# A change to a kernel

A Trainium2 kernel in raw Bass. Each change is traced through the code before it is run; then its result is given, and at the end why.

## The inputs

From the reference program:

~~~python
D_MODEL = 1024
BATCH = 1
SEQ = 2048
DEPTH = 1
DEC_BATCH = 8
DEC_SEQ = 1
PAST_LEN = 16384
PAGE_SIZE = 128
MIX_W = D_MODEL
H_A = D_MODEL // 256
DK = 128
DV = 128
W_A = H_A * DV
QKV_DIM = 2 * H_A * DK + H_A * DV
CONV_W = 4
DN_CHUNK = 64
W_B = MIX_W - W_A
H_B = 4
DH_B = W_B // H_B
GM_CHUNK = 128
D_FF = 4 * D_MODEL
OFF_G = QKV_DIM
OFF_A = OFF_G + W_A
OFF_B = OFF_A + H_A
OFF_U = OFF_B + H_A
OFF_V = OFF_U + W_B
PROJ_DIM = OFF_V + W_B
EPS = 1e-6
kernel_name = "hymba_gdn_gmlp_decode_step"
_drawn_inputs = setup_inputs
def setup_inputs(seed: int = 0) -> dict:
    key = jax.random.key(seed)
    ks = jax.random.split(key, 20)
    f32 = jnp.float32
    def nrm(k, shape, scale):
        return jax.random.normal(k, shape, f32) * scale
    dt = jnp.exp(jax.random.uniform(ks[8], (DEPTH, H_A), f32, math.log(1e-3), math.log(1e-1)))
    return {
        'x_prompt': nrm(ks[0], (BATCH, SEQ, D_MODEL), 1.0),
        'x_sample': nrm(ks[1], (DEC_BATCH, DEC_SEQ, D_MODEL), 1.0),
        'state_delta': nrm(ks[2], (DEPTH, DEC_BATCH, H_A, DK, DV), 0.05),
        'state_conv': nrm(ks[3], (DEPTH, DEC_BATCH, CONV_W - 1, QKV_DIM), 1.0),
        'norm_mix_g': 1.0 + nrm(ks[4], (DEPTH, D_MODEL), 0.05),
        'w_in': nrm(ks[5], (DEPTH, D_MODEL, PROJ_DIM), D_MODEL ** -0.5),
        'conv_w': nrm(ks[6], (DEPTH, CONV_W, QKV_DIM), CONV_W ** -0.5),
        'A_log': jnp.log(jax.random.uniform(ks[7], (DEPTH, H_A), f32, 1.0, 16.0)),
        'dt_bias': dt + jnp.log(-jnp.expm1(-dt)),
        'o_norm_g': 1.0 + nrm(ks[9], (DEPTH, DV), 0.05),
        'v_norm_g': 1.0 + nrm(ks[10], (DEPTH, W_B), 0.05),
        'w_s': nrm(ks[11], (DEPTH, H_B, GM_CHUNK, GM_CHUNK), GM_CHUNK ** -0.5),
        'b_s': 1.0 + nrm(ks[12], (DEPTH, H_B, GM_CHUNK), 0.1),
        'w_o': nrm(ks[13], (DEPTH, MIX_W, D_MODEL), MIX_W ** -0.5),
        'norm_ffn_g': 1.0 + nrm(ks[14], (DEPTH, D_MODEL), 0.05),
        'w_up': nrm(ks[15], (DEPTH, D_MODEL, D_FF), D_MODEL ** -0.5),
        'w_down': nrm(ks[16], (DEPTH, D_FF, D_MODEL), D_FF ** -0.5),
        'norm_f_g': 1.0 + nrm(ks[17], (D_MODEL,), 0.05),
    }
def setup_inputs(seed=0):
    import zlib
    import numpy as np
    out = dict(_drawn_inputs(seed))
    spreads = {}
    factors = {'o_norm_g': 3.177}
    for name, (base, spread) in spreads.items():
        noise = np.random.default_rng([zlib.crc32(name.encode()), seed]).standard_normal(out[name].shape)
        drawn = base * np.exp(spread * noise) if base else spread * noise
        out[name] = __import__('jax').numpy.asarray(drawn.astype(out[name].dtype))
    for name, factor in factors.items():
        out[name] = (out[name] * factor).astype(out[name].dtype)
    return out
~~~

## The kernel

This version passes the check below. Parts that the changes do not touch are left out, as marked.

~~~python
from contextlib import ExitStack
import concourse.bass as bass
from concourse import mybir
F32 = mybir.dt.float32
F32R = mybir.dt.float32r
I32 = mybir.dt.int32
ALU = mybir.AluOpType
ACT = mybir.ActivationFunctionType
AX = mybir.AxisListType
P = 128
D = 1024
KT = D // P
# ... lines 13 to 51 left out
def rsqrt(eng, sem, base, r, m, tmp, fused=False):
# ... lines 53 to 59 left out
    for _ in range(3):
# ... lines 61 to 81 left out
        self.ss, self.ms, self.rt, self.rs = (st.sb(tag + n, [P, cols]) for n in ("ss", "ms", "rt", "rs"))
        self.squared, self.ms_made, self.refined = c.sem(tag + "squared"), c.sem(tag + "ms_made"), c.sem(tag + "refined")
    def square(self, act, m, col, src, r=P):
        wait(act, self.squared, m)
        act.activation(self.junk[0:r, :], src, ACT.Square, accum_out=self.ss[0:r, col:col + 1]).then_inc(self.squared, 1)
    def scales(self, eng, pair, col, n=2, r=P):
        eng.wait_ge(self.squared, pair * 2 + n)
        cols = slice(col, col + n)
        eng.tensor_scalar(self.ms[0:r, cols], self.ss[0:r, cols], 1.0 / D, EPS, ALU.mult, ALU.add).then_inc(self.ms_made, 1)
        eng.wait_ge(self.ms_made, pair + 1)
        rsqrt(eng, self.refined, pair * RSQRT_STEPS, self.rs[0:r, cols], self.ms[0:r, cols], self.rt[0:r, cols])
    def scaled(self, eng, pair, col, out, src, gain, r=P):
        eng.wait_ge(self.refined, (pair + 1) * RSQRT_STEPS)
        return eng.scalar_tensor_tensor(out=out, in0=src, scalar=self.rs[0:r, col:col + 1], in1=gain[0:r, :],
                                        op0=ALU.mult, op1=ALU.mult)
class Shared:
    pass
class Stage:
    def __init__(self, nc, stack):
        self.nc, self.stack = nc, stack
    def sb(self, name, shape, dt=F32):
        return self.stack.enter_context(self.nc.sbuf_tensor(name, shape, dt))
IDENT_MADE = 2
def identity(c, pool, made):
    pool.memset(c.ident[:], 0.0).then_inc(made, 1)
    pool.wait_ge(made, 1)
    pool.affine_select(out=c.ident[:], in_=c.ident[:], compare_op=ALU.not_equal, fill=1.0, base=0,
                       pattern=[[-1, P]], channel_multiplier=1).then_inc(made, 1)
CONST_MADE = IDENT_MADE + 2
def constants(c, pool, made):
    n = IDENT_MADE
    def did(ins):
        nonlocal n
        n += 1
        ins.then_inc(made, 1)
        pool.wait_ge(made, n)
    did(pool.memset(c.ones[:], 1.0))
    did(pool.affine_select(out=c.upto[:], in_=c.ones[:], compare_op=ALU.is_ge, fill=0.0, base=0,
                           pattern=[[1, P]], channel_multiplier=-1))
def softplus_gates(c, st, ab_tok, rows, cols, a_log, dtb, g, beta, tag):
    sb, sem = st.sb, c.sem
    shape = [rows, cols, H]
    x, ax, e, l1, eb, nea, eb1 = (sb(tag + n, shape if n != "nea" else [rows, H])
                                  for n in ("x", "ax", "e", "l1", "eb", "nea", "eb1"))
    own_d, own_a = Own(sem(tag + "dve")), Own(sem(tag + "act"))
    x_made, e_made, logs, g_made = sem(tag + "x_made"), sem(tag + "e_made"), sem(tag + "logs"), sem(tag + "g_made")
    def act(eng):
        eng.activation(nea[:], a_log, ACT.Exp).then_inc(e_made, 1)
        eng.wait_ge(x_made, 1)
        own_a.did(eng, eng.activation(e[:], ax[:], ACT.Exp, scale=-1.0))
        eng.activation(eb[:], ab_tok[:, :, H:2 * H], ACT.Exp, scale=-1.0).then_inc(e_made, 1)
        eng.activation(l1[:], e[:], ACT.Ln, bias=1.0).then_inc(logs, 1)
    def dve(eng):
        bc = lambda ap: ap.unsqueeze(1).to_broadcast(shape)
        own_d.did(eng, eng.tensor_tensor(x[:], ab_tok[:, :, 0:H], bc(dtb), ALU.add))
        own_d.did(eng, eng.tensor_scalar(ax[:], x[:], -1.0, None, ALU.mult))
        eng.tensor_tensor(ax[:], ax[:], x[:], ALU.max).then_inc(x_made, 1)
        own_d.did(eng, eng.tensor_scalar(x[:], x[:], 0.0, None, ALU.max))
        eng.wait_ge(e_made, 2)
        own_d.did(eng, eng.tensor_scalar(eb1[:], eb[:], 1.0, None, ALU.add))
        own_d.did(eng, eng.reciprocal(beta, eb1[:]))
        eng.wait_ge(logs, 1)
        own_d.did(eng, eng.tensor_tensor(x[:], x[:], l1[:], ALU.add))
        own_d.did(eng, eng.tensor_tensor(x[:], x[:], bc(nea[:]), ALU.mult))
        eng.tensor_scalar(g, x[:], -1.0, None, ALU.mult).then_inc(g_made, 1)
    return act, dve, g_made
NB5 = 5
AB = 32 + 2 * H
WB = 412
HALF = P // 2
NEVER = 1000.0
EARLY_ROWS = 48
TILES = [None] + [*range(4, 8), *range(0, 4), *range(8, 12), *range(20, 24), *range(12, 16), *range(16, 20)]
NT = len(TILES)
GATES_DONE = TILES.index(NCONV + H - 1)
KEYS_AT = {**{6 + n: [n] for n in range(7)}, **{13 + n: [7 + 2 * n, 8 + 2 * n] for n in range(4)}, 17: [15]}
LAST_KEYS = 17
ROWS = [*range(8), None, *range(8, 16)]
NORM_GROUPS = [[0], [1], [2, 3], [4, 5], [6, 7], [8], [9, 10], [11, 12], [13, 14], [15, 16]]
PRODUCTS_AFTER = {4: [(0, 0)], 5: [(1, 0)], 7: [(0, 1)], 9: [(1, 1)], 11: [(0, 2)], 12: [(1, 2)], 14: [(0, 3)],
# ... lines 162 to 167 stand in the diff
    return "ab" if f is None else "conv" if f < NCONV else "gate" if f < NCONV + H else "plain"
def steps_at():
    total = sum((HALF - 1 - j) * j for j in range(1, HALF - 1))
    tiles = range(LAST_KEYS + 1, NT)
    out, done, j = {t: [] for t in tiles}, 0, 1
    for n, t in enumerate(tiles):
        while j < HALF - 1 and (done < total * (n + 1) / len(tiles) or t == NT - 1):
            out[t].append(j)
            done += (HALF - 1 - j) * j
            j += 1
    return out
STEPS_AT = steps_at()
def gates(c, io, st, bank, const_made):
    nc, sem = c.nc, c.sem
    al = st.sb("al_b", [P, H])
    dtb = st.sb("dtb_b", [P, H])
    ab_turned, sums, sums_copied, loaded = sem("ab_turned"), sem("sums"), sem("sums_copied"), sem("al_loaded")
    g_turned, gT_made, g_stored = sem("g_turned"), sem("gT_made"), sem("g_stored")
    ab_tok = bank[0][:, 0:(NCH + 1) * 8].rearrange("p (c q) -> p c q", q=8)
    ga = c.ga
    g_flat = st.sb("g_flat", [P, NCH + 1, H])
    dif = st.sb("g_dif", [P, NCH, H])
    gT = st.sb("gT", [NCH * H, P])
    own = Own(sem("gates_dve"))
    ga_exp = sem("ga_exp")
    act_g, dve_g, g_made = softplus_gates(c, st, ab_tok, P, NCH + 1, al[:], dtb[:], g_flat[:], ga[:, :, 1, :], "gp_")
    by_chunk = lambda ap: ap.rearrange("p (c h) -> p c h", h=H)
    upto, total = by_chunk(bank[1][:, 0:NCH * H]), by_chunk(bank[1][:, NCH * H:2 * NCH * H])
    flat = g_flat[:, 0:NCH, :].rearrange("p c h -> p (c h)")
    s_wide = c.ab_room[:, 1024:1024 + 2 * H * NS]
    s_exp, s_wide_made, s_ready, s_copied = sem("gs_exp"), sem("gs_wide_made"), sem("gs_ready"), sem("gs_copied")
    def sp(eng, step):
        if step == 1:
            eng.dma_start(al[:], io["A_log"][0:1, :].to_broadcast([P, H])).then_inc(loaded, 16)
            eng.dma_start(dtb[:], io["dt_bias"][0:1, :].to_broadcast([P, H])).then_inc(loaded, 16)
        else:
            eng.wait_ge(gT_made, 1)
            eng.dma_start(io["g_dram"], gT[:]).then_inc(g_stored, 16)
            eng.wait_ge(g_stored, 16)
    def pe(eng, step):
        if step == 1:
            for t in range(NCH):
                eng.matmul(bank[0][:, t * 8:(t + 1) * 8], c.ab[:, t * P:(t + 1) * P], c.both[:], start=True, stop=True)
            eng.matmul(bank[0][:, NCH * 8:(NCH + 1) * 8], c.ab[:, TW - P:TW], c.both[:], start=True, stop=True).then_inc(ab_turned, 1)
        elif step == 2:
            eng.wait_ge(g_made, 1)
            eng.wait_ge(const_made, CONST_MADE)
            eng.matmul(bank[1][:, 0:NCH * H], c.upto[:], flat, start=True, stop=True).then_inc(sums, 1)
            eng.matmul(bank[1][:, NCH * H:2 * NCH * H], c.ones[:], flat, start=True, stop=True).then_inc(sums, 1)
        else:
            eng.wait_ge(sums_copied, 1)
            eng.transpose(bank[0][0:NCH * H, 2 * P:3 * P], flat, c.ident[:]).then_inc(g_turned, 1)
            eng.wait_ge(s_wide_made, 2)
            eng.matmul(bank[1][:, 2 * P:2 * P + 2 * H * NS], c.ones[:], s_wide, start=True, stop=True).then_inc(s_ready, 1)
    def act(eng, step):
        if step == 1:
            eng.wait_ge(loaded, 32)
            eng.wait_ge(ab_turned, 1)
            act_g(eng)
        elif step == 2:
            eng.wait_ge(sums, 2)
            eng.activation(ga[:, 0:NCH, 3, :], upto, ACT.Exp).then_inc(ga_exp, 1)
            eng.activation(ga[:, 0:NCH, 5, :], total, ACT.Exp).then_inc(ga_exp, 1)
            eng.wait_ge(g_made, 1)
            eng.activation(ga[:, NCH, 3, :], g_flat[:, NCH, :], ACT.Exp).then_inc(s_exp, 1)
            eng.wait_ge(sums_copied, 1)
            eng.activation(ga[:, 0:NCH, 4, :], dif[:], ACT.Exp).then_inc(ga_exp, 1)
        else:
            eng.wait_ge(g_turned, 1)
            eng.activation(gT[:], bank[0][0:NCH * H, 2 * P:3 * P], ACT.Copy).then_inc(gT_made, 1)
            eng.wait_ge(s_ready, 1)
            eng.activation(c.s_gates[:], bank[1][:, 2 * P:2 * P + 2 * H * NS], ACT.Copy).then_inc(s_copied, 1)
    def dve(eng, step):
        if step == 1:
            eng.wait_ge(loaded, 32)
            eng.wait_ge(ab_turned, 1)
            dve_g(eng)
            eng.wait_ge(g_made, 1)
            own.did(eng, eng.tensor_copy(ga[:, :, 0, :], g_flat[:]))
        else:
# ... lines 248 to 253 left out
            for n, kind in enumerate((3, 1)):
                wide = s_wide[:, n * H * NS:(n + 1) * H * NS].rearrange("p (h b) -> p h b", h=H)
                eng.tensor_tensor(wide, along(ga[:, NCH, kind, :], NS), across(c.ident[:, P - NS:P]), ALU.mult).then_inc(s_wide_made, 1)
    return sp, pe, act, dve, ga_exp
class Keys:
    def __init__(self, c, io, room, bank, ga_exp):
        self.c, self.io, self.bank, self.ga_exp = c, io, bank, ga_exp
# ... lines 261 to 310 left out
    def scale(self, dve, n):
        c, s, nm, bank = self.c, self.s, self.nm[n % 2], self.bank[n % 2]
        dve.wait_ge(s["kk_ready"], n + 1)
        wait(dve, s[f"n_stored{n % 2}"], 48 * (n // 2))
        dve.tensor_tensor(heads(nm), heads(bank[:, :]), across(c.ident[:]), ALU.mult).then_inc(s["diag_made"], 1)
# ... lines 316 to 350 left out
def project(c, io, stack):
    nc, sem, psum = c.nc, c.sem, c.psum
# ... lines 353 to 368 left out
    c.both = sb("ab_both", [AB, 2 * H])
# ... lines 370 to 384 left out
    p_ready = sem("p_ready")
# ... lines 386 to 393 left out
    n_banks = (psum[4], psum[5], psum[6])
    g_sp, g_pe, g_act, g_dve, ga_exp = gates(c, io, st, (psum[5], psum[6]), const_made)
    keys = Keys(c, io, room, (psum[5], psum[6]), ga_exp)
    def width(t):
        return 2 * H if TILES[t] is None else P
    def blocks():
        out = []
        for g in range(NB5):
            cols = slice(g * WB, min((g + 1) * WB, TW))
            out.append((g, cols, psum[g][:, 0:cols.stop - cols.start]))
# ... lines 404 to 410 left out
    with nc.Block() as block:
        @block.sync
        def _(eng):
# ... lines 414 to 472 left out
        def _(eng):
# ... lines 474 to 484 left out
        def _(eng):
# ... lines 486 to 500 left out
            def split_hi(t):
# ... lines 502 to 507 left out
                if t == 0:
                    eng.wait_ge(const_made, IDENT_MADE)
                    eng.activation(w_hi[0][:, :, m:AB - m], across(c.ident[:, 0:AB - 4 * H], KT), ACT.Copy, scale=0.0)
                eng.activation(w_hi[t % 2][:, :, 0:m], w_raw[:, t % 2, :, 0:m], ACT.Copy).then_inc(whi_made, 1)
            def copy_ab(g):
                cols = blocks()[g][1]
                eng.wait_ge(ab_ready, g + 1)
                eng.activation(c.ab[:, cols], psum[7][0:AB, 0:cols.stop - cols.start], ACT.Copy).then_inc(ab_free, 1)
# ... lines 516 to 560 left out
        def _(eng):
# ... lines 562 to 572 left out
                    eng.tensor_tensor(h_lo[:, 4 * half:4 * half + 4, cols_of(i)], heads(n_banks[n % 3][:, 0:4 * r]),
                                      h_hi[:, 4 * half:4 * half + 4, cols_of(i)].bitcast(F32), ALU.subtract).then_inc(lo_made, 1)
            def split_lo(t):
                eng.wait_ge(whi_made, t + 1)
                m = width(t)
                low = w_hi[0][:, :, AB - m:AB] if t == 0 else w_lo[t % 2][:, :, 0:m]
                eng.tensor_tensor(low, w_raw[:, t % 2, :, 0:m], w_hi[t % 2][:, :, 0:m].bitcast(F32),
                                  ALU.subtract).then_inc(wlo_made, 1)
            def convolve_sample():
                did = lambda ins: s_own.did(eng, ins)
                out = c.s_qkv[:].rearrange("p (f b) -> p f b", f=NCONV)
                part = c.ab_room[:, 1152:1152 + NCONV * NS].rearrange("p (f b) -> p f b", f=NCONV)
                old = c.taps[:, :, 0:24].rearrange("p f (b j) -> p f b j", j=3)
                tap = lambda j: c.taps[:, :, 24 + j:25 + j].to_broadcast([P, NCONV, NS])
                eng.wait_ge(bank_free, NCONV * NB5)
                did(eng.tensor_tensor(out, old[:, :, :, 0], tap(0), ALU.mult))
                for j in (1, 2):
                    did(eng.tensor_tensor(part, old[:, :, :, j], tap(j), ALU.mult))
                    did(eng.tensor_tensor(out, out, part, ALU.add))
                did(eng.tensor_tensor(part, c.p_s[:, 0:NCONV, :], tap(3), ALU.mult))
                eng.tensor_tensor(out, out, part, ALU.add).then_inc(s_conv_made, 1)
            def convolve(t, f):
                tap = lambda j: c.taps[:, f, 24 + j:25 + j]
                eng.wait_ge(bank_free, t * NB5)
                wait(eng, y_stored, (t - 1) * 16)
                eng.tensor_scalar(y[:], line[:, 0:T], tap(0), None, ALU.mult).then_inc(conv, 1)
                for j in range(1, 4):
                    eng.wait_ge(conv, (t - 1) * 3 + j)
                    ins = eng.scalar_tensor_tensor(out=y[:], in0=line[:, j:j + T], scalar=tap(j), in1=y[:],
                                                   op0=ALU.mult, op1=ALU.add)
                    if j == 3:
                        ins.then_inc(conv_made, 1)
                    else:
                        ins.then_inc(conv, 1)
                eng.tensor_copy(c.tail[:, f:f + 1, :], line[:, T:T + 3].unsqueeze(1)).then_inc(tail_made, 1)
            eng.memset(c.x_s_room[:], 0.0).then_inc(xs_zeroed, 1)
            eng.wait_ge(const_made, IDENT_MADE)
            eng.tensor_tensor(c.both[:], c.ident[0:AB, 0:2 * H], c.ident[0:AB, AB - 2 * H:AB], ALU.add).then_inc(both_made, 1)
            eng.wait_ge(gain_loaded, 16)
            for i in range(2):
                col = slice(i, i + 1)
                eng.wait_ge(squared, i + 1)
                eng.tensor_scalar(ms[:, col], ss[:, col], 1.0 / D, EPS, ALU.mult, ALU.add).then_inc(first_ms_made, 1)
                eng.wait_ge(first_ms_made, i + 1)
                dve_rsqrt(eng, first_refined, i * DVE_RSQRT_STEPS, rs[:, col], ms[:, col], rt[:, col])
                normalise(i)
            for i in range(len(ROWS)):
                if 2 <= i + 1 < len(ROWS):
                    normalise(i + 1)
                cut_lo(i)
                if i in SPLIT_AFTER:
                    split_lo(SPLIT_AFTER[i])
                if i == 3:
                    eng.wait_ge(cw_turned, 1)
                    eng.tensor_copy(c.taps[:], psum[7][:, 0:NCONV * 28].rearrange("p (f r) -> p f r", r=28)).then_inc(taps_made, 1)
            eng.memset(line[:, 0:3], 0.0).then_inc(tail_made, 1)
            for t in range(1, NT):
                if t + 1 < NT:
                    split_lo(t + 1)
                if t in (2, 3):
                    g_dve(eng, t - 1)
                if t == 1:
                    eng.wait_ge(taps_made, 1)
                if kind_of(t) == "conv":
                    convolve(t, TILES[t])
                for n in KEYS_AT.get(t, []):
                    keys.scale(eng, n)
                if t == NCONV + 1:
                    convolve_sample()
                for j in STEPS_AT.get(t, []):
                    keys.eliminate(eng, j)
        @block.tensor
        def _(eng):
            def turn(i):
                r = rows_of(i)
                eng.wait_ge(xn_made, i + 1)
                for half in range(2):
                    n = 2 * i + half
                    wait(eng, lo_made, n - 2)
                    for q in range(4):
# ... lines 653 to 658 stand in the diff
                    wait(eng, ab_free, g)
                    bank = psum[7][0:AB, 0:cols.stop - cols.start]
                    for k in range(KT):
                        both = lambda: eng.matmul(bank, w_hi[0][:, k, 0:AB], h_hi[:, k, cols], start=k == 0, stop=k == KT - 1,
                                                  skip_group_check=True)
                        high = lambda: eng.matmul(bank[0:m, :], w_hi[0][:, k, 0:m], h_lo[:, k, cols], start=False, stop=False,
                                                  skip_group_check=True)
                        if k == 0:
                            both()
                            last = high()
                        else:
                            high()
                            last = both()
                    last.then_inc(ab_ready, 1)
                    return
                else:
                    wait(eng, bank_free, (t - 2) * NB5 + g + 1)
                    bank = blocks()[g][2]
                three_pass(eng, bank, [(w_hi[s][:, k, 0:m], w_lo[s][:, k, 0:m], h_hi[:, k, cols], h_lo[:, k, cols])
                                       for k in range(KT)]).then_inc(p_ready, 1)
            eng.wait_ge(const_made, IDENT_MADE)
# ... lines 680 to 685 stand in the diff
                        last = eng.transpose(psum[7][:, f * 28:(f + 1) * 28], cw_in[:, f * P:(f + 1) * P], c.ident[cw_rows, cw_rows])
                    last.then_inc(cw_turned, 1)
                for t, g in PRODUCTS_AFTER.get(i, []):
                    eng.wait_ge(wlo_made, t + 1)
                    if (t, g) == (0, 0):
                        eng.wait_ge(taps_made, 1)
                    eng.wait_ge(lo_made, 2 * (READY_AT[g] + 1))
                    product(t, g)
            for t in range(2, NT):
                eng.wait_ge(wlo_made, t + 1)
                for g in range(NB5):
                    product(t, g)
                    if t == 2 and g == 0:
                        eng.wait_ge(ab_free, NB5)
                        g_pe(eng, 1)
                if t in (2, 3):
# ... lines 702 to 707 stand in the diff
    gains_loaded = sem("gains_loaded")
    def sp(eng):
        eng.dma_start(c.o_gain[:], io["o_norm_g"][0:1, :].to_broadcast([P, P])).then_inc(gains_loaded, 16)
        eng.dma_start(c.v_gain[:], io["v_norm_g"][0:1, :].to_broadcast([P, HW])).then_inc(gains_loaded, 16)
        eng.dma_start(ws, io["w_s"][0].rearrange("h i j -> i h j")).then_inc(loaded, 16)
        eng.dma_start(c.b_row[:], io["b_s"].rearrange("a h i -> a (h i)").to_broadcast([P, HW])).then_inc(loaded, 16)
    def pool(eng):
        eng.wait_ge(loaded, 32)
        eng.affine_select(out=ws, in_=ws, compare_op=ALU.is_ge, fill=0.0, base=0,
                          pattern=[[0, H], [-1, P]], channel_multiplier=1).then_inc(masked, 1)
    def pe(eng):
        eng.wait_ge(masked, 1)
        for h in range(H):
            last = eng.transpose(head(psum[0], h), ws[:, h, :], c.ident[:])
        last.then_inc(turned, 1)
    def dve(eng):
        eng.wait_ge(turned, 1)
        eng.tensor_copy(c.wsT[:], psum[0][:, :]).then_inc(copied, 1)
    return sp, pool, pe, dve, copied, gains_loaded
NHB = H * NS
UNITS_S = NHB // 4
class SampleRows:
    def __init__(self, c, io, st):
        self.c, self.io = c, io
        sb, sem = st.sb, c.sem
        names = """states_loaded squared prod_made sums_ready raw_turned raw_copied raw_stored rs_made kq_made qkd_made
            vb_made rows_turned rows_copied kv_ready delta_made o_made o_squared o_summed delta_copied oms_made
            g_made oT_zeroed oa_made ob_made hi_made lo_made y_ready low_moved y_added dmask_made outer_ready updated state_stored""".split()
        self.s = {n: sem("s_" + n) for n in names}
        self.own, self.own_a = Own(sem("s_dve")), Own(sem("s_act"))
        self.rsqrt = sem("s_rsqrt")
        self.states = [c.ab_room[:, 0:NHB // 2 * P].rearrange("p (n v) -> p n v", v=P), sb("s_states", [P, NHB // 2, P])[:, :, :]]
        self.sq, self.ms, self.rt, self.rs = (sb("s_" + n, [P, 3 * NHB]) for n in ("sq", "ms", "rt", "rs"))
        self.kq, self.vbn = sb("s_kq", [P, 2, NHB]), sb("s_vbn", [P, NHB])
        self.prod, self.qkd, self.t, self.delta, self.o = (sb("s_" + n, [P, NHB]) for n in ("prod", "qkd", "t", "delta", "o"))
        self.og, self.oa, self.ob = (sb("s_" + n, [P, NHB]) for n in ("og", "oa", "ob"))
        self.vg, self.w00, self.b00, self.og_col = c.s_vg[:], c.s_w00[:], c.s_b00[:], c.s_og[:]
        room = c.taps[:].rearrange("p f r -> p (f r)")
        self.raw_rows, self.tail_rows = room[0:NCONV * NS, 0:P], room[0:NCONV * 3, P:2 * P]
        self.vb_rows, self.k_rows, self.d_rows = (sb("s_" + n, [NHB, P]) for n in ("vb_rows", "k_rows", "d_rows"))
        self.oT = sb("s_oT", [P, KT, HALF], F32R)
        self.q, self.k, self.v = (c.s_qkv[:, n * NHB:(n + 1) * NHB] for n in range(3))
        self.eg, self.beta = c.s_gates[:, 0:NHB], c.s_gates[:, NHB:2 * NHB]
        self.bank, self.turned = c.psum[6], c.psum[7]
    def state(self, n):
        return self.states[n // (NHB // 2)][:, n % (NHB // 2), :]
    def rows(self, group):
        return self.c.p_s[:, group * H:(group + 1) * H, :]
    def load_states(self, sp):
        for half in range(2):
            heads_of = slice(half * H // 2, (half + 1) * H // 2)
            for h in range(half * H // 2, (half + 1) * H // 2):
                at = (h % (H // 2)) * NS
                sp.dma_start(self.states[half][:, at:at + NS, :],
                             self.io["state_delta"][0, :, h].rearrange("b k v -> k b v")).then_inc(self.s["states_loaded"], 16)
    def store_rows(self, sp):
        io, stored = self.io, self.s["raw_stored"]
        sp.dma_start(io["new_conv_sample"][0, :, 0:2, :], io["state_conv"][0, :, 1:3, :]).then_inc(stored, 16)
        sp.wait_ge(self.s["raw_copied"], 2)
        for f in range(NCONV):
            cols = slice(f * P, (f + 1) * P)
            sp.dma_start(io["new_conv_sample"][0, :, 2, cols], self.raw_rows[f * NS:(f + 1) * NS, :]).then_inc(stored, 16)
            sp.dma_start(io["new_conv_prompt"][0, 0, :, cols], self.tail_rows[f * 3:(f + 1) * 3, :]).then_inc(stored, 16)
        sp.wait_ge(self.s["rows_copied"], 2)
        for h in range(H):
            sp.dma_start(io["new_gmlp_v_sample"][0, :, 0, h * P:(h + 1) * P], self.vb_rows[h * NS:(h + 1) * NS, :]).then_inc(stored, 16)
    def store_states(self, sp):
        for h in range(H):
            sp.wait_ge(self.s["updated"], 2 * h + 2)
            sp.dma_start(self.io["new_delta_sample"][0, :, h].rearrange("b k v -> k b v"),
                         self.states[h // 2][:, (h % 2) * NS:(h % 2 + 1) * NS, :]).then_inc(self.s["state_stored"], 16)
        sp.wait_ge(self.s["state_stored"], 16 * H)
        sp.wait_ge(self.s["raw_stored"], 16 * (1 + 2 * NCONV + H))
    def pe_sums(self, pe):
        s, ones = self.s, self.c.ones[:]
        pe.transpose(self.turned[0:NCONV * NS, 0:P], self.c.p_s[:, 0:NCONV, :].rearrange("p f b -> p (f b)"), self.c.ident[:])
        pe.transpose(self.turned[0:NCONV * 3, P:2 * P], self.c.tail[:].rearrange("p f j -> p (f j)"),
                     self.c.ident[:]).then_inc(s["raw_turned"], 1)
        pe.wait_ge(s["squared"], 2)
        pe.matmul(self.bank[:, 0:2 * NHB], ones, self.sq[:, 0:2 * NHB], start=True, stop=True)
# ... lines 788 to 792 left out
    def pe_rows(self, pe):
# ... lines 794 to 797 left out
        pe.transpose(self.turned[0:NHB, 2 * P:3 * P], self.vbn[:], self.c.ident[:])
        pe.transpose(self.turned[0:NHB, 3 * P:4 * P], self.kq[:, 0, :], self.c.ident[:]).then_inc(s["rows_turned"], 1)
# ... lines 800 to 806 left out
    def pe_delta(self, pe):
        s = self.s
        pe.wait_ge(s["o_squared"], 1)
        pe.transpose(self.turned[0:NHB, P:2 * P], self.delta[:], self.c.ident[:])
# ... lines 811 to 854 left out
    def pool_masks(self, pool, u):
        self_mask = self.c.ident[0:NHB, 4 * u:4 * u + 4]
# ... lines 857 to 860 left out
        c, s, own, bank = self.c, self.s, self.own, self.bank
# ... lines 862 to 871 left out
        s, bank = self.s, self.bank
# ... lines 873 to 933 left out
def mix(c, io, stack):
    nc, sem, psum = c.nc, c.sem, c.psum
# ... lines 936 to 942 left out
    bX, bY, bO, bD, bE, bF, bG, bH = (b[:, :] for b in psum)
# ... lines 944 to 966 left out
    S, ga = c.S, c.ga
# ... lines 968 to 987 left out
        return [x if 0 <= x < NCH else None for x in (n, n - 1, n - 2)]
    def raw_tile(f, group):
        return pv[:, group * H:(group + 1) * H, rows_of(f)]
    def turn(pe, bank, src):
        for h in range(H):
            last = pe.transpose(head(bank, h), head(src, h), c.ident[:])
        return last
    def by_head(pe, bank, lhsT, rhs, opens=True, closes=True, group=False):
        for h in range(H):
            last = pe.matmul(head(bank, h), head(lhsT, h), head(rhs, h), start=(h == 0 if group else True) and opens,
                             stop=(h == H - 1 if group else True) and closes, skip_group_check=group)
        return last
    def pe_out(pe, o, half, part):
        hi, lo, bank, cols = oT_hi[o % 2], oT_lo[o % 2], (bG, bH)[half], slice(half * 512, (half + 1) * 512)
        if o == 0 and half == 0:
            pe.wait_ge(wo_lo_made, (H, KT)[part])
        if (o, half, part) == (0, 0, 0):
            pe.wait_ge(rows.s["qkd_made"], 1)
        if (o, half, part) == (0, 1, 0):
            pe.wait_ge(rows.s["delta_copied"], 1)
        if part == 0:
            pe.wait_ge(s["oTb_lo"], o + 1)
            wait(pe, s["x1_made"], 2 * (o - 1) + 1 + half)
        else:
            pe.wait_ge(s["oTa_lo"], o + 1)
        last = three_pass(pe, bank, [(hi[:, k, :], lo[:, k, :], c.wo_hi[:, k, cols], c.wo_lo[:, k, cols])
                                     for k in (range(H, KT) if part == 0 else range(H))], start=part == 0, stop=part == 1)
        if part == 1:
            last.then_inc(s["wo_ready"], 1)
    def pe_pass(pe, n):
        f, q, o = stages(n)
        F, L, O = f is not None, q is not None, o is not None
        if O:
            pe_out(pe, o, 0, 0)
        if o == 0:
            rows.pe_delta(pe)
        if L:
            if q == 0:
                pe.wait_ge(s["zeroed"], 3)
            wait(pe, s["s_updated"], q)
            wait(pe, s["oa_part"], q)
            by_head(pe, bO, kt[q % 2], S).then_inc(s["p_ready"], 1)
        if O:
            pe.wait_ge(s["oa_made"], o + 1)
            wait(pe, s["oTa_lo"], o)
            turn(pe, bX, oa).then_inc(s["oT_ready"], 1)
            pe_out(pe, o, 1, 0)
        if F:
            pe.wait_ge(s["v_loaded"], 16 * (f + 1))
            wait(pe, s["q_squared"], f)
            turn(pe, bD, vraw).then_inc(s["pt_v"], 1)
            pe.wait_ge(s["gate_loaded"], 16 * (f + 1))
            wait(pe, s["qkm_made"], f)
            turn(pe, bE, graw).then_inc(s["pt_g"], 1)
        if L:
            if q == 0:
                pe.wait_ge(ws_copied, 1)
            pe.wait_ge(s["vbn_made"], q + 1)
            by_head(pe, bF, vbn, c.wsT).then_inc(s["gm_ready"], 1)
            pe.wait_ge(s["r_made"], q + 1)
            pe.wait_ge(s["u_final"], q + 1)
            by_head(pe, bY, U, R).then_inc(s["w_ready"], 1)
        if O:
            pe_out(pe, o, 0, 1)
        if L:
            pe.wait_ge(s["qe_made"], q + 1)
            by_head(pe, bO, qe[q % 2], S, closes=False, group=True)
            pe.wait_ge(s["w_made"], q + 1)
            pe.wait_ge(s["qkm_made"], q + 1)
            by_head(pe, bO, qkm, w, opens=False, group=True).then_inc(s["o_ready"], 1)
            pe.wait_ge(s["kd_made"], q + 1)
            by_head(pe, bX, kd[q % 2], w).then_inc(s["sd_ready"], 1)
        if F:
            pe.wait_ge(s[f"qt_loaded{f % 2}"], 16 * (f // 2 + 1))
            pe.wait_ge(s["v_copied"], f + 1)
            turn(pe, bD, qt[f % 2]).then_inc(s["pt_q"], 1)
            pe.wait_ge(s["kt_loaded"], 16 * (f + 1))
            pe.wait_ge(s["g_copied"], f + 1)
            turn(pe, bE, kt[f % 2]).then_inc(s["pt_k"], 1)
            pe.wait_ge(s["vb_loaded"], 16 * (f + 1))
# ... lines 1068 to 1073 stand in the diff
                last = pe.matmul(head(bY[0:HALF, :], h, HALF), head(N21[f % 2][HALF:P, :], h, HALF), head(U, h)[HALF:P, HALF:P],
                                 start=True, stop=True)
            last.then_inc(s["x_ready"], 1)
        if O:
            pe_out(pe, o, 1, 1)
        if F:
            pe.wait_ge(s["kd_made"], f + 1)
            by_head(pe, bE, kt[f % 2], qt[f % 2]).then_inc(s["qk_ready"], 1)
            pe.wait_ge(s["xs_made"], f + 1)
            for h in range(H):
                last = pe.matmul(head(bY[0:HALF, :], h, HALF), head(T64[f % 2][0:HALF, :], h, HALF), head(xs[:, :], h, HALF),
                                 start=True, stop=True)
            last.then_inc(s["y_ready"], 1)
    def x1_add(dve, o, half):
        cols = slice(half * 512, (half + 1) * 512)
        dve.wait_ge(s["wo_ready"], 2 * o + 1 + half)
        dve.wait_ge(s[f"xres_loaded{o % 2}"], 16 * (o // 2 + 1))
        wait(dve, s[f"x1_stored{o % 2}"], 16 * (o // 2))
        wait(dve, x1_squared, o - 1)
        dve.tensor_tensor(x1[o % 2][:, cols], (bG, bH)[half], xres[o % 2][:, cols], ALU.add).then_inc(s["x1_made"], 1)
    def build_u(dve, f):
        t = heads(T64[f % 2][:])
        u = heads(U[:])
        q32 = HALF // 2
        for b in range(2):
            for a in range(2):
                at = b * HALF + a * q32
                dve.transpose(u[at:at + q32, :, at:at + q32], t[at:at + q32, :, a * q32:(a + 1) * q32])
            low, up = b * HALF + q32, b * HALF
            ins = dve.transpose(u[up:up + q32, :, low:low + q32], t[low:low + q32, :, 0:q32])
        ins.then_inc(s["u_turned"], 1)
    def dve_pass(dve, n):
        f, q, o = stages(n)
        F, L, O = f is not None, q is not None, o is not None
        if n >= 3:
            x1_add(dve, n - 3, 1)
        if L:
            dve.wait_ge(s["p_ready"], q + 1)
            dve.wait_ge(s["av_made"], q + 1)
            for h in range(H):
                ins = dve.scalar_tensor_tensor(out=head(R, h), in0=head(bO, h), scalar=c.negg[:, q, h:h + 1],
                                               in1=head(av, h), op0=ALU.mult, op1=ALU.add)
            ins.then_inc(s["r_made"], 1)
        if O:
            dve.wait_ge(s["oTa_hi"], o + 1)
            dve.tensor_tensor(oT_lo[o % 2][:, 0:H, :], heads(bX), oT_hi[o % 2][:, 0:H, :].bitcast(F32),
                              ALU.subtract).then_inc(s["oTa_lo"], 1)
        if L:
            dve.wait_ge(s["gm_ready"], q + 1)
            wait(dve, s["oTb_lo"], q)
            dve.tensor_tensor(ob[:], bF, c.b_row[:], ALU.add).then_inc(s["ob_sum"], 1)
        if F:
            dve.wait_ge(s[f"t64_loaded{f % 2}"], 32 * (f // 2 + 1))
            if L:
                dve.wait_ge(s["w_ready"], q + 1)
            if f == 0:
                dve.wait_ge(s["zeroed"], 3)
            build_u(dve, f)
            if f == 0:
                rows.dve_rows(dve)
        if O:
            x1_add(dve, o, 0)
        if L:
            dve.wait_ge(s["oTb_hi"], q + 1)
            dve.tensor_tensor(oT_lo[q % 2][:, H:KT, :], heads(ob[:]), oT_hi[q % 2][:, H:KT, :].bitcast(F32),
                              ALU.subtract).then_inc(s["oTb_lo"], 1)
            dve.wait_ge(s["sd_ready"], q + 1)
            for h in range(H):
                ins = dve.scalar_tensor_tensor(out=head(S, h), in0=head(S, h), scalar=ga[:, q, 5, h:h + 1], in1=head(bX, h),
                                               op0=ALU.mult, op1=ALU.add)
            ins.then_inc(s["s_updated"], 1)
            dve.wait_ge(s["o_squared"], q + 1)
            dve.wait_ge(s["epsq_made"], q + 1)
            dve.scalar_tensor_tensor(out=ms[:, 0:H], in0=oss[:], scalar=1.0 / DK, in1=epsq[q % 2][:],
                                     op0=ALU.mult, op1=ALU.add).then_inc(s["ms_made"], 1)
        if F:
            dve.wait_ge(s["vb_squared"], f + 1)
            dve.tensor_scalar(ms[:, H:H + 1], ss8[:], 1.0 / HW, EPS, ALU.mult, ALU.add).then_inc(s["ms_made"], 1)
        if F or L:
            dve.wait_ge(s["ms_made"], n + min(n + 1, NCH))
            dve_rsqrt(dve, s["rsqrt"], n * DVE_RSQRT_STEPS, rs[:], ms[:], rt[:])
        if L:
            wait(dve, s["oT_ready"], q)
            dve.tensor_tensor(heads(oa[:]), heads(bO), along(rs[:, 0:H]), ALU.mult).then_inc(s["oa_part"], 1)
# ... lines 1158 to 1186 left out
    def act_pass(act, n):
# ... lines 1188 to 1206 left out
        if L:
# ... lines 1208 to 1214 left out
            for h in range(H):
                ins = act.activation(head(sqo, h), head(bO, h), ACT.Square, accum_out=oss[:, h:h + 1])
# ... lines 1217 to 1350 left out
    with nc.Block() as block:
        @block.sync
        def _(sp):
# ... lines 1354 to 1374 left out
        def _(pe):
# ... lines 1376 to 1405 left out
        def _(dve):
# ... lines 1407 to 1433 left out
        def _(act):
# ... lines 1435 to 1450 left out
        def _(pool):
# ... lines 1452 to 1471 left out
def ffn(c, io, stack):
    nc, sem, psum = c.nc, c.sem, c.psum
# ... lines 1474 to 1506 left out
    acc_loaded = [[sem(f"acc_loaded{b}_{i}") for i in range(NBT)] for b in range(2)]
# ... lines 1508 to 1510 left out
    finals = [Stats(c, st, f"ff{b}_", junk) for b in range(2)]
# ... lines 1512 to 1529 left out
    def turn_bank(i, half):
        if i < SECOND:
            return psum[4 + (2 * i + half) % 4]
        return psum[half if i == SECOND else 2 + half]
    def zblocks(blk, i):
        ends = (ZW, 2 * ZW, W if blk else BLK)
        return [(b, slice(b * ZW, ends[b]), psum[(i * NZ + b) % ZB][:, 0:ends[b] - b * ZW]) for b in range(NZ)]
    def units(blk):
        before = 2 * blk
        out = sample_units() if blk == 1 else []
        out += [(u + before, slice((u // 2) * P, (u // 2 + 1) * P), u % 2, psum[ZB + (u + before) % ZB][:, :],
                 slot(blk, u // 2)[:, (u % 2) * 512:(u % 2 + 1) * 512]) for u in range(2 * NBT)]
        return out
    def sample_units():
        return [(u, None, u, psum[ZB + u][0:2 * PAD, :], s_acc[:, u * 512:(u + 1) * 512]) for u in range(2)]
    def outputs_before(blk, gi):
        return (NG * UNITS[0] if blk else 0) + gi * UNITS[blk]
    with nc.Block() as block:
        @block.sync
        def _(eng):
# ... lines 1550 to 1613 left out
        def _(pool):
# ... lines 1615 to 1626 left out
        def _(act):
# ... lines 1628 to 1656 left out
            act.activation(z_sample, heads(c.ident[:], GH), ACT.Copy, scale=0.0).then_inc(s["z_padded"], 1)
# ... lines 1658 to 1691 left out
        def _(dve):
# ... lines 1693 to 1815 left out
        def _(pe):
# ... lines 1817 to 1826 left out
            def down(unit, js, first, last):
                u, toks, half, bank, _ = unit
# ... lines 1829 to 1868 left out
            def turn(i):
                r = rows_of(i)
                pe.wait_ge(xn_made, i + 1)
                for half in range(2):
                    wait(pe, lo_made, 2 * i + half - (3 if i < SECOND + 2 else 1))
                    for q in range(4):
                        last = pe.transpose(turn_bank(i, half)[:, q * r:(q + 1) * r],
                                            xn[0:r, i % XN, (4 * half + q) * P:(4 * half + q + 1) * P], c.ident[0:r, 0:r])
# ... lines 1877 to 1914 left out
def build(nc, named):
    with ExitStack() as stack:
# ... lines 1917 to 1942 left out
        c.psum = [stack.enter_context(nc.psum_tensor(f"bank{i}", [P, 512], F32)) for i in range(8)]
        keep = Stage(nc, stack)
        c.ident = keep.sb("ident", [P, P])
# ... lines 1946 to 1973 left out
                c.S = k2.sb("S", [P, HW])
# ... lines 1975 to 1993 left out
def kernel(**inputs):
# ... lines 1995 to 2008 left out
    return tuple(r.results[0][f"out_{name}_dram"] for name, _ in _OUTS)
~~~

## The check

Each version is built for the chip and then run in the instruction-level simulator with its race detector on. The run must end, and the outputs must be finite and agree with the reference within bounds. A version can fail by a data race, a semaphore race, a deadlock, NaN or inf, wrong values, a read of memory that it has not written, or a refusal by the build. The simulator fills memory that was never written with NaN and refuses most reads of bytes that still belong to an earlier tile. The race detector takes semaphore waits and drains, with what follows from them, as order. Queue order serves between TensorE's matmuls and transposes, except in the row-tile case below; on another engine it does not order a compute instruction's write after an earlier compute instruction's read, whatever the distance. It also counts as data races, when nothing orders them, two engines on one PSUM bank and 32-partition quadrant, reads included; two matmuls from different row tiles of one tiling mode into one bank and quadrant; and two Pool instructions in which different Q7 cores both read or both write the same 16 partitions, the cores being counted from each operand's start partition. A wait on an engine's compute instruction covers its earlier compute instructions. Most reads of SBUF or PSUM bytes last written under another tensor's name are refused, padding included.

## Change 1, to the kernel above

~~~diff
--- before.py
+++ after.py
@@ -162,6 +162,7 @@
                   16: [(1, 3), (0, 4), (1, 4)]}
 AB_COPIED_AFTER = {6: 0, 9: 1, 13: 2, 16: 3}
 SPLIT_AFTER = {2: 0, 3: 1}
+AWAKE_AFTER = {0: 7, 1: 13, 3: 7, 4: 5}
 READY_AT = (3, 6, 10, 13, 16)
 def kind_of(t):
     f = TILES[t]
@@ -653,6 +654,9 @@
                         last = eng.transpose(n_banks[n % 3][:, q * r:(q + 1) * r],
                                              xn[0:r, i % 2, (4 * half + q) * P:(4 * half + q + 1) * P], c.ident[0:r, 0:r])
                     last.then_inc(turned, 1)
+            def stay_awake(n, bank):
+                for _ in range(n):
+                    eng.transpose(bank[:, 0:P], c.ident[:], c.ident[:])
             def product(t, g):
                 cols, s, m = blocks()[g][1], t % 2, width(t)
                 if t == 0:
@@ -680,6 +684,8 @@
             eng.wait_ge(both_made, 1)
             for i in range(len(ROWS)):
                 turn(i)
+                if i in AWAKE_AFTER:
+                    stay_awake(AWAKE_AFTER[i], psum[0])
                 if i == 2:
                     eng.wait_ge(cw_loaded, 32)
                     for f in range(NCONV):
@@ -702,6 +708,7 @@
                     g_pe(eng, t)
                 for n in KEYS_AT.get(t, []):
                     keys.products(eng, n)
+            stay_awake(8, psum[7])
 def mix_constants(c, io, ws):
     nc, sem, psum = c.nc, c.sem, c.psum
     loaded, masked, turned, copied = sem("ws_loaded"), sem("ws_masked"), sem("ws_turned"), sem("ws_copied")
@@ -1068,6 +1075,9 @@
             if L:
                 pe.wait_ge(s["ob_sum"], q + 1)
             turn(pe, bF, braw).then_inc(s["pt_b"], 1)
+            if f == 0:
+                for _ in range(14):
+                    pe.transpose(bO[:, 0:P], c.ident[:], c.ident[:])
             pe.wait_ge(s[f"n21_loaded{f % 2}"], 16 * (f // 2 + 1))
             pe.wait_ge(s["u_turned"], f + 1)
             for h in range(H):
~~~

### Trace

1. The hunks, in order.
- `AWAKE_AFTER = {0: 7, 1: 13, 3: 7, 4: 5}`: row indices and counts.
- `stay_awake(n, bank)` in `project`: n transposes of `c.ident` into `bank[:, 0:P]`, on TensorE, no increment.
- A call after `turn(i)` for i = 0, 1, 3, 4, into `psum[0]`.
- A call of 8 into `psum[7]`, after the `for t in range(2, NT)` loop.
- `pe_pass` in `mix`: 14 transposes into `bO[:, 0:P]` when `f == 0`.

2. Operand rules. `c.ident` is `keep.sb("ident", [P, P])`, F32 in SBUF. The destinations are [128, 128] F32, 512 of a bank's 2048 bytes. Moving and stationary operands may be the same tile, since both are only read. K = M = 128 is a full array tile. The transposes are legal for TensorE.

3. Is the identity written first? Pool does the memset and the `affine_select`, each adding 1 to `made`. The tensor body runs `eng.wait_ge(const_made, IDENT_MADE)`, with value 2, before `both_made` and the row loop. The later Pool constants write `c.ones` and `c.upto`. All new reads of ident in `project` follow that wait, and `mix` comes later on the same queue. Closed.

4. `psum[0]` in the row loop. Trip i=0: `turn(0)` writes n_banks[0] and [1], that is `psum[4]` and `psum[5]`, then 7 transposes go to `psum[0]`. Trip i=1: banks 6 and 4, then 13. Trip i=2: no dummies, and the cw transposes go to `psum[7]`. Trip i=3: 7. Trip i=4: 5, then `PRODUCTS_AFTER[4]` = (0, 0), which uses `psum[7][0:AB]`. Trip i=5: `product(1, 0)`, whose bank is `blocks()[0][2]`, `psum[0][:, 0:412]`.
Could a reader of `psum[0]` be active during the dummies? The tile results there become readable by `p_ready` only after `product(1, 0)`, which is later in TensorE order. The last dummy is at i=4, so none lands inside an accumulation of `psum[0]`.

5. Does the dummy's written state spoil `product(1, 0)`? The body of `three_pass` is left out, but `pe_out` passes it `start=part == 0`, so it takes a start flag and the project call uses its default. That same bank is reused at t=3 over older results, so the group must open by clearing. The Trainium skill's PSUM page states that a first matmul clears the bits of the whole bank and overwrites. The dummies leave nothing that older products would not.

6. Row tiles. `turn` for the short sample rows uses fewer rows, but in banks 4 to 6. The cw transposes use `cw_rows` in `psum[7]`, 28 rows against K=128 for the 8 late ones, so another mode. `psum[0]` sees only K=128 instructions. No pair of row tiles within one mode arises.

7. `psum[7]` at the end of `project`. Its printed users are the cw transposes, read by DVE into `c.taps` (`taps_made`), and `product(0, g)`, read by ACT in `copy_ab` (`ab_free`). TensorE waits `taps_made >= 1` at (0, 0). At t=2, g=0 it runs `eng.wait_ge(ab_free, NB5)`, all five copies, before `g_pe(eng, 1)`. `Keys` and `gates` both receive `(psum[5], psum[6])`, and tiles 1 onward use `psum[0]` to `psum[4]`. So all printed readers are finished before the 8 writes. Parts of ACT and Keys are left out; no printed line gives them bank 7.

8. After those 8, who touches bank 7 in `mix`? `self.turned` is `c.psum[7]`; its first printed writers are TensorE transposes in `pe_sums`, followed by `raw_turned`. A wait on that increment covers the earlier dummies. `bH` is first written by `pe_out(pe, o, 1, 0)`, at pass 2. Those are in TensorE order too.

9. `bO` in `mix` is the third bank, `psum[2]`. Pass 0: `stages(0)` gives f=0, q=None, o=None. Only the F blocks run: bD, bE and bF are turned, then 14 dummies write bO, then bY gets the half-row matmuls. Pass 1 has f=1, so no dummies; `by_head(pe, bO, kt[q % 2], S)` opens each head with start=True. DVE reads bO for `R` only after `p_ready`, and ACT squares it after the first `o_ready` work. None can read during pass 0.
The grouped accumulation in bO begins at pass 1, after the dummies. The last trips have f=None and add nothing.
Do the sample rows use bO? `self.bank` is `psum[6]`, and `mix_constants` uses `psum[0]`. As for a project reader of `psum[2]`, the `nc.Block()` boundary separates the two stages' work.

10. Could the neighbouring half-row matmuls conflict? They write bY, another bank, with U, N21 and T64 in SBUF. Their waits `n21_loaded` and `u_turned` remain directly in front of them. The dummies are issued before these waits and need nothing from them, so no cycle forms.

11. Counts: no added instruction increments or waits, so every threshold keeps its meaning. No SBUF is allocated.

12. Forecast: a pass. The riskiest new access is the 8 writes to `psum[7]` while other engines finish `project`; `eng.wait_ge(ab_free, NB5)`, with the earlier `taps_made` wait, closes it. What remains is an unseen user of bank 7 or bank 2 in the omitted lines.

Verdict before the run: it passes the check (chance of passing: 93 in 100).

### Result

The version passed the check. It also gave the right result on a Trainium2 chip.

## Why change 1 passed

A near version failed with a data race:

~~~text
PsumBankConflict: PSUM bank conflict (core 0): Activation READ(bank4) and the earlier PE WRITE(bank4) both use PSUM bank 4, partitions 0-31, and nothing orders them: the earlier instruction is PE instruction #3233 and engine Activation is only synchronized with PE instructions through #3225.
Prior Instruction I-5943 :  PE Matmult out=[dt.float32@bank4_set:[[512, 128], [1, 128]]] in=[dt.float32@ident_set:[[128, 128], [1, 128]], dt.float32@ident_set:[[128, 128], [1, 128]]] start_tensor_calc=True stop_tensor_calc=True is_transpose=True tile_size=(128, 128) tile_position=(0, 0) 
[cut]
~~~

From that version to this one:

~~~diff
--- before.py
+++ after.py
@@ -709,5 +709,5 @@
                 for n in KEYS_AT.get(t, []):
                     keys.products(eng, n)
-            stay_awake(8, psum[4])
+            stay_awake(8, psum[7])
 def mix_constants(c, io, ws):
     nc, sem, psum = c.nc, c.sem, c.psum
~~~

The weakest place is `stay_awake(8, psum[7])`: eight full-height writes with no wait in front, at the end of `project`. Bank 7 has been quiet since early on. Its printed readers are the DVE copy into `c.taps`, covered by `eng.wait_ge(taps_made, 1)`, and `copy_ab`, covered by `eng.wait_ge(ab_free, NB5)` at t = 2. TensorE passes both long before t = 24, and later tiles use banks 0 to 4.

The near version differs only in `psum[4]`. That is the bank of g = 4, so `product(24, 4)` has just filled it. Its evacuation waits for the product, likely through `p_ready`, and no wait holds the dummies back until that read ends. The message fits: Activation is synchronized through PE #3225 and meets PE write #3233, exactly eight later, so #3225 is likely the last matmul of that product and #3233 the eighth dummy. Both operands are `ident_set`. The Activation line is not printed.

The deciding rule, that two engines on one PSUM bank and quadrant need an order, is in the message and on the Trainium skill's PSUM page, which calls the collision a hardware error. The near version on a chip: not run.

The trace in hindsight. The forecast was right. Step 7 decided it, by naming bank 7's printed readers and the waits on `taps_made` and `ab_free` that finish them; step 4 clears `psum[0]` by order, since every dummy there comes before `product(1, 0)`. Step 5 rests on the unseen body of `three_pass`, step 7 on unseen ACT and `Keys` lines, and step 9 on an unseen reader of bank 2 and on the boundary between the two `nc.Block()` stages. The simulator run settles the doubt about an unseen conflicting user of banks 7 and 2; the chip run shows a right result. The trace never contrasted bank 7 with the bank of the last product, which is where the near version broke.

To carry over. When dummy matmuls or transposes are added after a loop of products, find every engine that reads the chosen PSUM bank and the TensorE wait, or the barrier, that covers each read; the last product's bank has none unless one is written.
